# A change to a kernel

A Trainium2 kernel in raw Bass. Each change is traced through the code before it is run; then its result is given, and at the end why.

## The inputs

From the reference program:

~~~python
D_MODEL = 1024
BATCH = 1
SEQ = 256
DEPTH = 2
GRID_W = 64
CTX_LEN = 256
EPS = 1e-6
N_HEADS = 8
HEAD_DIM = 64
V_DIM = 2 * HEAD_DIM
QK_W = N_HEADS * 2 * HEAD_DIM
ATTN_W = N_HEADS * V_DIM
ROPE_HALF = HEAD_DIM // 2
ROPE_BASE = 10000.0
Q_BLOCK = 128
POOL_SIZES = (2, 4, 8, 16)
N_POOL_GROUPS = 4
POOL_W = D_MODEL
POOL_G = POOL_W // N_POOL_GROUPS
CONV_W = D_MODEL
CONV_K = 3
N_BRANCH = 3
N_MOD = 6
N_KEYS = 128
N_EXPERTS = N_KEYS * N_KEYS
PEER_HEADS = 8
PEER_TOPK = 16
PEER_QDIM = 256
PEER_HALF = PEER_QDIM // 2
PEER_CHUNK = 128
Q_OFF = 0
K_OFF = Q_OFF + QK_W
V_OFF = K_OFF + QK_W
POOL_OFF = V_OFF + ATTN_W
CIN_OFF = POOL_OFF + POOL_W
CB_OFF = CIN_OFF + CONV_W
CC_OFF = CB_OFF + CONV_W
GATE_OFF = CC_OFF + CONV_W
IN_W = GATE_OFF + N_BRANCH * D_MODEL
PLE_DIM = 256
MIX_WIDTH = D_MODEL
RET_HEAD_DIM = 128
RET_HEADS = (MIX_WIDTH // 2) // RET_HEAD_DIM
RET_WIDTH = RET_HEADS * RET_HEAD_DIM
MOBA_HEAD_DIM = 128
MOBA_WIDTH = MOBA_HEADS * MOBA_HEAD_DIM
def setup_inputs(seed=0):
    out = dict(first_inputs(seed))
    for name, value in second_inputs(seed + 1).items():
        if name != "x":
            out[name + "_2"] = value
    return out
def setup_inputs(seed=0):
    import zlib
    import numpy as np
    out = dict(_drawn_inputs(seed))
    spreads = {}
    factors = {'q_norm_g': 5.734,
     'k_norm_g': 5.631,
     'lam_vecs': 2.861,
     'attn_norm_g': 4.069,
     'pool_scale': 3.441,
     'norm_g_2': 2.954,
     'ret_norm_g_2': 6.261,
     'q_norm_g_2': 8.0,
     'k_norm_g_2': 8.0,
     'ple_norm_g_2': 15.82}
    for name, (base, spread) in spreads.items():
        noise = np.random.default_rng([zlib.crc32(name.encode()), seed]).standard_normal(out[name].shape)
        drawn = base * np.exp(spread * noise) if base else spread * noise
        out[name] = __import__('jax').numpy.asarray(drawn.astype(out[name].dtype))
    for name, factor in factors.items():
        out[name] = (out[name] * factor).astype(out[name].dtype)
    return out
~~~

## The kernel

This version passes the check below. Parts that the changes do not touch are left out, as marked.

~~~python
import itertools
import math
from contextlib import ExitStack
import numpy as np
import concourse.bass as bass
from concourse import mybir
F32 = mybir.dt.float32
U32 = mybir.dt.uint32
ALU = mybir.AluOpType
ACT = mybir.ActivationFunctionType
AX_X = mybir.AxisListType.X
P = 128
BANK = 512
D = 1024
KC = D // P
SEQ = 256
NT = 2
N_HEADS, HEAD_DIM = 8, 64
# ... lines 19 to 23 left out
PEER_HEADS, TOPK = 8, 16
STEPS = 2 * PEER_HEADS
RING, LAG = 16, 2
RING_BESIDE = 10
TAKEN, TAKEN_FROM = 4, 430
EARLY = (0, 1, 2)
# ... lines 30 to 35 stand in the diff
WIDER_FROM = 440
RET_HEADS = 4
AHEAD_GATES, AHEAD_BLOCKS = 4, 6
# ... lines 39 to 49 left out
class Signal:
    def __init__(self, sem, counts, step):
        self.sem, self.counts, self.step, self.n = sem, counts, step, 0
    def inc(self, ins, *key):
        self.n += self.step
        ins.then_inc(self.sem, self.step)
        if key:
            self.counts.put(key, self.n)
        return self.n
class Lane:
# ... lines 60 to 65 left out
    def inc(self, ins, *key):
        self.last = self.ops.inc(ins, *key)
    def until(self, signal, value):
        if self.passed.get(signal, 0) < value:
            self.e.wait_ge(signal.sem, value)
            self.passed[signal] = value
    def wait_ge(self, of, *key):
        signal = of.ops if isinstance(of, Lane) else of
        self.until(signal, signal.counts.at(key))
# ... lines 75 to 79 left out
    def mark(self, *key):
        self.ops.counts.put(key, max(self.ops.n, 1))
# ... lines 82 to 86 left out
        for first, last, program in sides:
# ... lines 88 to 91 left out
    for slot in main:
# ... lines 93 to 96 left out
class Kernel:
    def __init__(self, nc, ctx, counts, dram):
        self.nc, self.d, self.counts = nc, dram, counts
        def signal(name, step):
            return Signal(ctx.enter_context(nc.semaphore(name)), counts, step)
        self.pe = Lane("pe", nc.tensor, signal("pe_ops", 1))
        self.act = Lane("act", nc.scalar, signal("act_ops", 1))
        self.dve = Lane("dve", nc.vector, signal("dve_ops", 1))
        self.pool = Lane("pool", nc.gpsimd, signal("pool_ops", 1))
        self.sp = Lane("sp", nc.sync, signal("sp_ops", 1))
        self.engines = (self.pe, self.act, self.dve, self.pool)
        self.w_in = [signal(f"weights_landed{s}", 16) for s in range(4)]
        self.row_in = [signal(f"row_landed{s}", 16) for s in range(6)]
        self.start_in = signal("start_landed", 16)
        self.ctx_in = signal("ctx_landed", 16)
        self.c_in = signal("c_landed", 16)
        self.bmod_in = signal("b_mod_landed", 16)
        self.gain_in = signal("gain_landed", 16)
        self.lam_in = signal("lam_landed", 16)
        self.taps_in = signal("taps_landed", 16)
        self.band_in = signal("band_landed", 16)
# ... lines 118 to 123 stand in the diff
        self.mods_out = [signal(f"mods_stored{g}", 16) for g in range(3)]
        self.proj_out = signal("proj_stored", 16)
        self.conv_out_sem = signal("conv_stored", 16)
        self.gate_in = [signal(f"gate_rows_landed{c}", 16) for c in range(2)]
        self.gathered = [signal(f"gathered{s}", 16) for s in range(RING)]
        self.w_release, self.mod_slot = [None] * 4, {}
# ... lines 130 to 138 left out
        self.merged = sb("merged", 4, D)
# ... lines 140 to 143 left out
        self.tmp = sb("tmp", 4, BANK)
        self.ident = sb("ident", P)
        self.rope = sb("rope", 2, 4, 32)
        self.small = sb("small", 640)
        self.tmp2 = sb("tmp2", 4, BANK)
        self.mrow = sb("mrow", BANK)
        self.smallu = sb("smallu", 96, dt=U32)
        self.ps = ctx.enter_context(nc.psum_tensor("ps", [P, 8, BANK], F32))
        self.minus_half = self.small[:, 0:1]
# ... lines 153 to 158 stand in the diff
        return self.big[:, tile, 3 * D:4 * D]
    def end(self, lane, stage):
        lane.mark("end", stage, lane.name)
# ... lines 162 to 164 left out
    def load_w(self, sp, s, parts, release, *key):
        if self.w_release[s]:
            sp.wait_ge(self.pe, *self.w_release[s])
        for dst, src in parts[:-1]:
            self.w_in[s].inc(sp.e.dma_start(dst, src))
        self.w_in[s].inc(sp.e.dma_start(*parts[-1]), "w", *key)
        self.w_release[s] = release
    def wk(self, s, kc=KC):
        return self.w[s][:, 0:kc * BANK].rearrange("p (k n) -> p k n", k=kc)
    def load_row(self, sp, i, row, *key, dst=None):
        n = row.shape[-1]
        dst = self.bc[:, i, 0:n] if dst is None else dst
        self.row_in[i].inc(sp.e.dma_start(dst, row.broadcast_to((P, n))), "row", *key)
    def linear_load(self, sp, name, c, source, kc=KC, last=0):
        self.load_w(sp, c % 2, [(self.wk(c % 2, kc), source(c))], (name, "mm", c, last), name, c)
    def linear_sp(self, sp, name, chunks, source, kc=KC, last=0):
        for c in range(chunks):
            self.linear_load(sp, name, c, source, kc, last)
    def linear_pe(self, pe, name, lhs, tiles, chunks, out, kc=KC, rows=P, flip=0, guard=None, beside=None):
        nb = len(tiles)
        for c in range(chunks):
            s = c % 2
            pe.wait_ge(self.w_in[s], "w", name, c)
            for i, tile in enumerate(tiles):
                b = (c + flip) % 2 * nb + i
# ... lines 190 to 193 left out
                for k in range(kc):
                    ins = pe.e.matmul(self.ps[0:rows, b, :], lhs(k, tile), self.wk(s, kc)[:, k, :], start=k == 0, stop=k == kc - 1)
# ... lines 196 to 230 left out
    def norm_dve(self, dve, name, tiles, dst, slots, modulated):
# ... lines 232 to 244 left out
        for i, tile in enumerate(tiles):
# ... lines 246 to 252 left out
        dve.mark(name, "normed")
# ... lines 254 to 263 left out
        dve.inc(dve.x.scalar_tensor_tensor(out=gain, in0=scale, scalar=1.0, in1=gain, op0=ALU.add, op1=ALU.mult))
# ... lines 265 to 271 left out
    def expert_norm_dve(self, dve, name, tile):
# ... lines 273 to 277 left out
        dve.inc(dve.x.scalar_tensor_tensor(out=out, in0=self.h[:, tile, :], scalar=s, in1=gain, op0=ALU.mult, op1=ALU.mult))
        dve.inc(dve.x.tensor_tensor(out, out, shift, ALU.add), name, "normed", tile)
        if tile:
            dve.mark(name, "normed")
    def start_sp(self, sp):
        d = self.d
        self.mods_start_sp(sp)
        self.mod_load(sp, 0, 0)
        self.mod_load(sp, 1, 1)
# ... lines 287 to 289 left out
        self.mod_load(sp, 2, 2)
        self.mod_load(sp, 3, 3)
    def start_pool(self, pool):
        pool.inc(pool.e.iota(self.smallu[:, 64:80], pattern=[[1, TOPK]], base=0, channel_multiplier=0), "iota")
# ... lines 294 to 299 stand in the diff
    def mod_place(self, n):
        return slice((1 + n % 3) * P, (2 + n % 3) * P)
    def mods_start_sp(self, sp):
        self.c_in.inc(sp.e.dma_start(self.small[:, 32:48].rearrange("p (k s) -> p k s", s=2), self.d["c_cols"]), "c")
        self.bmod_in.inc(sp.e.dma_start(self.ident[:, :], self.d["ident"]))
        self.bmod_in.inc(sp.e.dma_start(self.small[:, 416:432], self.d["norm1_cols"]))
        self.bmod_in.inc(sp.e.dma_start(self.mrow[0:96, 0:P], self.d["b_mod"].rearrange("l (c n) -> (l c) n", n=P)), "b_mod")
# ... lines 307 to 312 stand in the diff
                sp.wait_ge(self.mods_out[(12 * l + c) % 3], "mods", 12 * l + c)
# ... lines 314 to 330 stand in the diff
        picked = self.ident[0:98, :].rearrange("p (g s) -> p g s", g=4)[:, :, 0:2]
        pe.wait_ge(self.act, "mod copied", n)
        ins = pe.e.matmul(self.ps[:, 6 + n % 2, P:P + 8], self.mrow[0:98, self.mod_place(n)], picked, start=True, stop=True)
        pe.inc(ins, "mod turned", n)
    def mod_out_act(self, act, n):
        l, c, at = n // 12, n % 12, self.mod_place(n)
        act.wait_ge(self.pe, "mod", n)
        if n >= 3:
            if (n - 3) % 12 < 4:
                act.wait_ge(self.pe, "mod turned", n - 3)
            else:
                act.wait_ge(self.mods_out[n % 3], "mods", n - 3)
        act.inc(act.e.copy(self.mrow[0:98, at], self.ps[0:98, 6 + n % 2, 0:P]), "mod copied", n)
        if 0 < c < 4:
            self.mod_column_act(act, n - 1)
        elif c >= 4:
            act.wait_ge(act, "mod copied", n)
            for g in range(4):
                stored = act.e.dma_start(self.d["mods"][l][:, c * BANK + g * P:c * BANK + (g + 1) * P], self.mrow[32 * g:32 * g + 2, at])
                self.mods_out[n % 3].inc(stored, *(("mods", n) if g == 3 else ()))
    def mod_column_act(self, act, n):
        first = 32 * (n // 12) + 8 * (n % 12)
        act.wait_ge(self.pe, "mod turned", n)
        act.inc(act.e.copy(self.mcol[:, first:first + 8], self.ps[:, 6 + n % 2, P:P + 8]), "mod column", n)
    def mod_columns_dve(self, dve, l):
        scale = self.mcol[:, 32 * l + 16:32 * l + 32].rearrange("p (k s) -> p k s", s=2)
        gain = self.small[:, 416 + 8 * l:424 + 8 * l].unsqueeze(2).broadcast_to((P, KC, 2))
        dve.wait_ge(self.bmod_in, "b_mod")
        dve.wait_ge(self.act, "mod column", 12 * l + 3)
        dve.inc(dve.x.scalar_tensor_tensor(out=scale, in0=scale, scalar=1.0, in1=gain, op0=ALU.add, op1=ALU.mult), "mod gain", l)
    def rstd_dve(self, dve, name, tiles, dst):
        n = len(tiles)
# ... lines 363 to 366 left out
        for i, tile in enumerate(tiles):
            dve.inc(dve.x.tensor_scalar(dst(i), self.h[:, tile, :], self.small[:, 8 + i:9 + i], None, ALU.mult), name, "scaled", i)
    def modulated_pe(self, pe, name, src, n):
        for k in range(KC):
            for t in range(n):
                if not k:
                    pe.wait_ge(self.dve, name, "scaled", t)
                ins = pe.e.transpose(self.ps[:, k, t * P:(t + 1) * P], src(t)[:, k * P:(k + 1) * P], self.ident[:, :])
            pe.inc(ins, name, "turn", k)
    def modulated(self, lane, name, l, streams, dst):
        for k in range(lane is self.dve, KC, 2):
            lane.wait_ge(self.pe, name, "turn", k)
            lane.wait_ge(self.dve, "mod gain", l)
# ... lines 380 to 414 left out
    def first_modulated(self, lane, stream, ks):
        for k in ks:
# ... lines 417 to 419 left out
            lane.wait_ge(self.dve, "mod gain", 0)
# ... lines 421 to 440 left out
    def mod_dve(self, dve):
        cT, sg = self.small[:, 32:48], self.small[:, 64:80]
# ... lines 443 to 449 left out
    def norm_rope_dve(self, dve, l, tile, scratch):
# ... lines 451 to 459 left out
        dve.inc(dve.x.tensor_tensor(qk, qk, ss.unsqueeze(2).broadcast_to((P, 32, 64)), ALU.mult))
        gg = g.rearrange("p (a d) -> p a d", a=2).unsqueeze(2).broadcast_to((P, 2, 16, 64))
        dve.inc(dve.x.tensor_tensor(qk4, qk4, gg, ALU.mult))
        self.rotate_dve(dve, qk, self.rope[:, 0, tile, :], self.rope[:, 1, tile, :], 32, 32, sq)
    def k_norm_dve(self, dve, l, tile, scratch):
# ... lines 465 to 471 left out
        dve.inc(dve.x.tensor_tensor(k, k, ss.unsqueeze(2).broadcast_to((P, 16, 64)), ALU.mult))
        dve.inc(dve.x.tensor_tensor(k, k, self.small[:, 192:256].unsqueeze(1).broadcast_to((P, 16, 64)), ALU.mult))
# ... lines 474 to 478 left out
    def norm_rope_pool(self, pool, l, tile):
# ... lines 480 to 482 left out
        pool.inc(pool.e.tensor_tensor(ss, ss, self.minus_half.broadcast_to((P, n)), ALU.pow), "rope", l, tile, "rstd")
    def rotate_dve(self, dve, x, cos, sin, segs, half, scratch):
        x1, x2 = x[:, :, 0:half], x[:, :, half:2 * half]
        c = cos.unsqueeze(1).broadcast_to((P, segs, half))
        s = sin.unsqueeze(1).broadcast_to((P, segs, half))
# ... lines 488 to 496 left out
    def columns(self, name, l, c):
        return self.d[name][l, c].rearrange("p (k n) -> p k n", n=BANK)
    def w_cols(self, l, first):
# ... lines 500 to 512 stand in the diff
        return 2 if tile < 2 else 4
    def conv_sp(self, sp, l, beside):
        self.taps_in.inc(sp.e.dma_start(self.small[:, 288:312].rearrange("p (k t) -> p k t", t=3), self.d["conv_w"][l]), "taps", l)
        for c in range(KC):
            s = c % 2
            view = self.w[s][:, 0:3 * D].rearrange("p (k g n) -> p k g n", k=KC, g=3)
# ... lines 519 to 524 stand in the diff
            view = self.w[s][:, 0:3 * D].rearrange("p (k g n) -> p k g n", k=KC, g=3)
            pe.wait_ge(self.w_in[s], "w", "conv", l, c)
            if c > 1:
                pe.wait_ge(self.dve, "conv", l, "out", c - 2)
            for g in (2, 0, 1):
                for k in range(KC):
                    ins = pe.e.matmul(self.ps[:, 3 * s + g, 0:n], view[:, k, g, :], self.xT[:, k, 0:n], start=k == 0, stop=k == KC - 1)
                pe.inc(ins, "conv", l, "mm", c, g)
            beside(c)
    def conv_act(self, act, l, n, beside):
        for c in range(KC):
            s = c % 2
            act.wait_ge(self.pe, "conv", l, "mm", c, 2)
            if c > 1:
                act.wait_ge(self.dve, "conv", l, "out", c - 2)
            act.inc(act.e.copy(self.tmp2[:, s, 0:n], self.ps[:, 3 * s + 2, 0:n]), "conv", l, "c gate", c)
            beside(c)
    def conv_dve(self, dve, l, streams):
# ... lines 543 to 548 left out
        for c in range(KC):
# ... lines 550 to 553 left out
            dve.wait_ge(self.act, "conv", l, "c gate", c)
            dve.wait_ge(self.pe, "conv", l, "mm", c, 1)
# ... lines 556 to 559 left out
            dve.inc(dve.x.tensor_tensor(self.bb[:, c * BANK:c * BANK + n], self.tmp2[:, 2 + s, 0:n], self.ps[:, 3 * s + 1, 0:n], ALU.mult),
                    "conv", l, "out", c)
            if c % 2:
                self.heads_norm_dve(dve, l, c // 2, self.tmp)
    def gated_sp(self, sp, l, branch, product, beside=None):
        name = ("gated", l, branch)
        n = 2
        for c in range(2):
            s = 0 if product == "conv" else c
            self.load_w(sp, s, [(self.wk(s), self.w_cols(l, GATE_OFF + branch * D + c * BANK))], (name, "gate", c, n - 1), name, "gate", c)
            if beside:
                beside(2 * c)
            if product == "conv":
                self.load_w(sp, 1, [(self.wk(1), self.columns("conv_out_w", l, c))], (name, "product", c, n - 1), name, "product", c)
            if beside:
                beside(2 * c + 1)
        if product == "pool":
            self.load_w(sp, 2, [(self.pool_w(), self.d["pool_w"][l].rearrange("p (g k n) -> p g k n", g=4, k=2))],
                        (name, "product", 1, n - 1), name, "product", 0)
# ... lines 579 to 582 left out
    def gated_pe(self, pe, l, branch, tiles, product, beside=None):
        name, n = ("gated", l, branch), len(tiles)
        for c in range(2):
            s = 0 if product == "conv" else c
            pe.wait_ge(self.w_in[s], "w", name, "gate", c)
# ... lines 588 to 596 left out
            for i, tile in enumerate(tiles):
# ... lines 598 to 601 left out
                if product == "conv":
                    pe.wait_ge(self.w_in[1], "w", name, "product", c)
# ... lines 604 to 607 left out
                else:
                    pe.wait_ge(self.w_in[2], "w", name, "product", 0)
# ... lines 610 to 618 left out
    def gated_act(self, act, l, branch, tiles, product, beside=None):
# ... lines 620 to 630 left out
    def gated_dve(self, dve, l, branch, tiles, product, first, scale_row=None, beside=None):
# ... lines 632 to 656 left out
    def pool_pe(self, pe, l, streams, project):
        tiles = list(range(2 * streams))
# ... lines 659 to 671 left out
    def pool_act(self, act, l, streams, project):
        tiles = list(range(2 * streams))
# ... lines 674 to 704 left out
    def att_pe(self, pe, l):
        units, key = self.att_units(), ("att", l)
        nu, total = len(units), len(units) * N_HEADS // 2
# ... lines 708 to 754 left out
    def att_act(self, act, l):
        units, key = self.att_units(), ("att", l)
        nu, total = len(units), len(units) * N_HEADS // 2
# ... lines 758 to 794 left out
    def att_dve(self, dve, l):
        units = self.att_units()
        nu = len(units)
        bank = lambda n: 2 * ((n + 2) % 4)
# ... lines 799 to 809 left out
        key, total = ("att", l), len(units) * N_HEADS // 2
# ... lines 811 to 846 left out
    def att_norm_pool(self, pool, l):
        ss = self.small[:, 256:264]
        for tile in range(2):
            pool.wait_ge(self.dve, "att norm", l, tile, "mean")
            pool.inc(pool.e.tensor_tensor(ss, ss, self.minus_half.broadcast_to((P, 8)), ALU.pow), "att norm", l, tile, "rstd")
    def residual_sp(self, sp, name, weight, l, last):
        self.linear_sp(sp, name, 2, lambda c: self.columns(weight, l, c), last=last)
    def tile_squares_act(self, act, name, tile):
        junk = self.tmp[:, 0:2, :].rearrange("p a b -> p (a b)")
# ... lines 856 to 874 left out
    def tile_turn_pe(self, pe, name, tile):
        for half in range(2):
            for j in range(4):
                k = 4 * half + j
                ins = pe.e.transpose(self.ps[:, 4 + 2 * tile + half, j * P:(j + 1) * P], self.norm_row(name, tile)[:, k * P:(k + 1) * P], self.ident[:, :])
# ... lines 880 to 885 left out
    def tile_product_pe(self, pe, name, c, tile):
        pe.wait_ge(self.w_in[c % 2], "w", name, c)
        for k in range(KC):
            ins = pe.e.matmul(self.ps[:, 2 * tile + c % 2, :], self.lhs(k, tile), self.wk(c % 2)[:, k, :], start=k == 0, stop=k == KC - 1)
# ... lines 890 to 892 left out
    def layer0_sp(self, sp):
        self.linear_load(sp, "q0", 0, lambda c: self.w_cols(0, c * BANK), last=1)
        self.ctx_in.inc(sp.e.dma_start(self.h[:, 2:4, :], self.d["ctx"].rearrange("b (t p) d -> p (b t) d", p=P)), "ctx rows")
# ... lines 896 to 911 stand in the diff
        self.pool_scale_sp(sp, 0)
        self.gated_sp(sp, 0, 1, "pool")
        self.after(sp, "pooled0")
        self.att_sp(sp, 0)
        self.mix_sp(sp, 0)
    def mix_sp(self, sp, l):
        self.gated_sp(sp, l, 0, None)
        self.first_q_in.inc(sp.e.dma_start(self.first_w(), self.columns("peer_wq", l, 0)[:, :, 0:2 * P]), "first wq", l)
        self.after(sp, ("att", l))
        self.mods_stored(sp, l, range(2, 6))
        self.load_row(sp, 0, self.mod_row(l, 0)(2), "gate2", l, 0)
# ... lines 923 to 928 stand in the diff
        return self.big[:, 1, 2 * D:4 * D].rearrange("p (k t) -> p k t", k=KC)
    def layer0_pe(self, pe):
        pe.wait_ge(self.bmod_in, "b_mod")
        pe.wait_ge(self.dve, "c silu")
        for n in range(3):
            self.mod_pe(pe, n)
        self.first_turn_pe(pe, 0, range(KC))
        self.mod_pe(pe, 3)
        self.mod_turn_pe(pe, 3)
        lhs = self.first_lhs(pe)
        def between_q(c, i):
            if (c, i) == (1, 0):
                self.first_turn_pe(pe, 1, range(4))
            elif (c, i) == (1, 1):
                self.first_turn_pe(pe, 1, range(4, KC))
# ... lines 944 to 961 stand in the diff
        self.after(pe, "convolved0")
        self.pool_pe(pe, 0, 1, True)
        self.end(pe, "pooled0")
# ... lines 965 to 968 left out
    def mix_turn_pe(self, pe, l, tile):
        pe.wait_ge(self.dve, ("gated", l, 0), "merge", 1, tile)
        for half in range(2):
            for j in range(4):
                k = 4 * half + j
                ins = pe.e.transpose(self.ps[:, 4 + 2 * tile + half, j * P:(j + 1) * P], self.merged[:, tile, k * P:(k + 1) * P], self.ident[:, :])
            pe.inc(ins, f"mT{l}", "turn", 2 * tile + half)
    def mix_product_pe(self, pe, l, tile, c):
        pe.wait_ge(self.w_in[c], "w", f"mix{l}", c)
        pe.wait_ge(self.act, ("gated", l, 0), "tanh", c, tile)
        pe.wait_ge(self.act, f"mT{l}", "turned", 2 * tile + 1)
        for k in range(KC):
            ins = pe.e.matmul(self.ps[:, 2 * tile + c, :], self.mixT()[:, k, tile * P:(tile + 1) * P], self.wk(c)[:, k, :],
                              start=k == 0, stop=k == KC - 1)
        pe.inc(ins, f"mix{l}", "mm", c, tile)
    def mix_pe(self, pe, l):
        name = ("gated", l, 0)
        self.after(pe, ("att", l))
        for tile in range(2):
            for c in range(2):
                pe.wait_ge(self.w_in[c], "w", name, "gate", c)
                for k in range(KC):
                    ins = pe.e.matmul(self.ps[:, 2 * tile + c, :], self.lhs(k, tile), self.wk(c)[:, k, :], start=k == 0, stop=k == KC - 1)
# ... lines 992 to 1000 left out
    def layer0_act(self, act):
        for n in range(2):
            self.mod_out_act(act, n)
        act.wait_ge(self.start_in, "start")
        self.first_norm_act(act, 0)
        for n in range(2, 4):
            self.mod_out_act(act, n)
        self.mod_column_act(act, 3)
# ... lines 1009 to 1011 left out
        def between_q(c, i):
            if c == 0 and i == 1:
                self.mod_out_act(act, 4)
                self.first_modulated(act, 1, range(4))
            elif c == 1 and i == 0:
                self.first_modulated(act, 1, range(4, KC))
            elif c == 1:
                self.mod_out_act(act, 5)
        for c in range(2):
            for i in range(2):
                act.wait_ge(self.pe, "q0", "mm", c, i)
                act.inc(act.e.copy(self.big[:, i, c * BANK:(c + 1) * BANK], self.ps[:, c * 2 + i, :]), "q0", "out", c, i)
# ... lines 1024 to 1032 stand in the diff
        self.after(act, "convolved0")
        self.pool_act(act, 0, 1, True)
        self.end(act, "pooled0")
# ... lines 1036 to 1044 left out
    def gate0_at(self, tile, c):
        return self.tmp[:, (0 if tile else 2) + c, :]
# ... lines 1047 to 1052 left out
    def mix_act(self, act, l):
# ... lines 1054 to 1057 left out
        self.mix_turned_act(act, l, 0)
        self.gate0_act(act, l, 1, 1)
        self.mix_turned_act(act, l, 1)
# ... lines 1061 to 1072 stand in the diff
        self.gated_dve(dve, 0, 2, [0, 1], "conv", True)
        self.end(dve, "convolved0")
        self.after(dve, "convolved0")
# ... lines 1076 to 1090 left out
    def mix_residual_dve(self, dve, l, tile, c):
        cols = slice(c * BANK, (c + 1) * BANK)
        hh, t = self.h[:, tile, cols], self.tmp[:, tile, :]
# ... lines 1094 to 1096 left out
    def mix_dve(self, dve, l):
        self.att_norm_dve(dve, l)
        dve.mark("att normed", l)
# ... lines 1100 to 1167 left out
    def band1_pe(self, pe):
# ... lines 1169 to 1172 left out
        pe.wait_ge(self.act, "mod copied", 20)
# ... lines 1174 to 1185 left out
    def layer1_pe(self, pe):
# ... lines 1187 to 1192 left out
        pe.wait_ge(self.w_in[0], "w", self.gated1(1), "product", 0)
# ... lines 1194 to 1276 left out
    def ahead_prep_sp(self, sp):
# ... lines 1278 to 1281 left out
        sp.wait_ge(self.dve, "ctx", "conv", "all")
# ... lines 1283 to 1297 left out
    def ahead_modulated(self, lane, turn):
        lane.wait_ge(self.dve, "mod gain", 1)
# ... lines 1300 to 1331 left out
    def ahead_gate_pe(self, pe):
        for g in range(AHEAD_BLOCKS):
            xT = self.aheadT() if g < AHEAD_GATES else self.ahead_convT()
            yield self.ahead_at(KC + g, 0)
            pe.wait_ge(self.w_in[g % 2], "w", "ahead gate", g)
# ... lines 1337 to 1368 left out
    def ahead_pe(self, pe):
        xT, place = self.aheadT(), self.ahead_place()
        proj_w, conv_w = self.ahead_w()
        for turn in range(KC):
            yield self.ahead_at(turn, 0)
            pe.wait_ge(self.w_in[0], "w", "ahead proj", turn)
# ... lines 1375 to 1384 left out
            pe.wait_ge(self.w_in[1], "w", "ahead conv", turn)
# ... lines 1386 to 1394 left out
    def ahead_act(self, act):
        place = self.ahead_place()
        for turn in range(KC):
# ... lines 1398 to 1409 left out
            act.wait_ge(self.pe, "ahead", "conv", turn, 2)
# ... lines 1411 to 1414 left out
    def ahead_dve(self, dve):
# ... lines 1416 to 1419 left out
        for turn in range(KC):
            yield self.ahead_at(turn, 36 / 40)
            dve.wait_ge(self.act, "ahead", "c gate", turn)
            dve.wait_ge(self.pe, "ahead", "conv", turn, 0)
# ... lines 1424 to 1429 left out
            dve.wait_ge(self.pe, "ahead", "conv", turn, 1)
            dve.inc(dve.x.tensor_tensor(self.ahead_convT()[:, turn, :], y, place[1], ALU.mult), "ahead", "convolved", turn)
    def side_plan(self, name, stages, first, last):
        total = sum(time for _, time, _ in stages)
        plan, at, n = {"emptied": []}, first, 0
        for stage, time, by in stages:
# ... lines 1436 to 1440 left out
    def slot(self, name, stage, share, lag=0):
# ... lines 1442 to 1454 left out
    def side_linear_sp(self, sp, name, stage, chunks, source, slots=(0, 1)):
# ... lines 1456 to 1458 left out
    def side_linear_pe(self, pe, name, stage, chunks, lhs, slots=(0, 1), first=0, n_all=None):
        n_all = n_all or 2 * chunks
        for c in range(chunks):
            s = slots[c % 2]
            for i in range(2):
                n = first + 2 * c + i
                for k in range(KC):
                    if k % 2 == 0:
                        yield self.slot(name, stage, (n + k / KC) / n_all)
                    if k == 0:
                        pe.wait_ge(self.w_in[s], "w", name, stage, c)
                        bank = self.side_take(pe, name, stage, n)
                    ins = pe.e.matmul(self.ps[:, bank, :], lhs(k, i), self.wk(s)[:, k, :], start=k == 0, stop=k == KC - 1)
                pe.inc(ins, name, stage, c, i)
    def side_copied_act(self, act, name, stage, chunks, dst, n_all=None):
# ... lines 1474 to 1489 left out
    def side_gated_pe(self, pe, name, stage, product, lhs, turned, ready=None):
        parts = 2 if product else 1
        for c in range(2):
            s = {None: c, "conv": 0, "pool": 1}[product]
            for i in range(2):
                n = 2 * parts * c + i
                for k in range(KC):
                    if k % 2 == 0:
                        yield self.slot(name, stage, (n + k / KC) / (4 * parts))
                    if k == 0:
                        pe.wait_ge(self.w_in[s], "w", name, stage, "gate", c)
                        bank = self.side_take(pe, name, stage, n)
                    ins = pe.e.matmul(self.ps[:, bank, :], lhs(k, i), self.wk(s)[:, k, :], start=k == 0, stop=k == KC - 1)
                pe.inc(ins, name, stage, "gate", c, i)
            for i in range(2 if product else 0):
# ... lines 1505 to 1508 left out
                if product == "conv":
                    for k in range(KC):
                        if k % 2 == 0:
                            yield self.slot(name, stage, (n + k / KC) / 8)
                        if k == 0:
                            pe.wait_ge(self.w_in[1], "w", name, stage, "product", c)
                            bank = self.side_take(pe, name, stage, n)
                        ins = pe.e.matmul(self.ps[:, bank, :], turned(k)[:, i * P:(i + 1) * P], self.wk(1)[:, k, :], start=k == 0, stop=k == KC - 1)
                else:
                    yield self.slot(name, stage, n / 8)
                    pe.wait_ge(self.w_in[0], "w", name, stage, "product", 0)
                    bank = self.side_take(pe, name, stage, n)
# ... lines 1521 to 1539 left out
    def side_gated_dve(self, dve, name, stage, product, sg, merged, src, first, scale_row=None):
# ... lines 1541 to 1565 left out
    def side_conv_pe(self, pe, name, stage, rhs):
        for c in range(KC):
            s = c % 2
            view = self.w[s][:, 0:3 * D].rearrange("p (k g n) -> p k g n", k=KC, g=3)
            for j, g in enumerate((2, 0, 1)):
                n = 3 * c + j
                for k in range(KC):
                    if k % 4 == 0:
                        yield self.slot(name, stage, (n + k / KC) / 24)
                    if k == 0:
                        pe.wait_ge(self.w_in[s], "w", name, stage, c)
                        bank = self.side_take(pe, name, stage, n)
# ... lines 1578 to 1605 left out
    def side_band_pe(self, pe, name, stage, src, band):
        for cc in range(KC):
            yield self.slot(name, stage, cc / KC)
            bank = self.side_take(pe, name, stage, cc)
# ... lines 1610 to 1617 left out
    def ctx_views(self):
        flat = self.big[:, :, :].rearrange("p a n -> p (a n)")
        early = flat[:, 12288:14336]
        tmp = self.tmp[:, :, :].rearrange("p a b -> p (a b)")
# ... lines 1622 to 1657 left out
    def ctx_pe(self, pe):
# ... lines 1659 to 1673 left out
        for n in range(4):
# ... lines 1675 to 1677 left out
            bank = self.side_take(pe, name, "turn", n)
# ... lines 1679 to 1685 left out
    def ctx_act(self, act):
# ... lines 1687 to 1701 left out
        for n in range(4):
# ... lines 1703 to 1706 left out
            bank = self.side_bank(name, "turn", n)
# ... lines 1708 to 1740 left out
        dve.inc(dve.x.scalar_tensor_tensor(out=gain, in0=scale, scalar=1.0, in1=gain, op0=ALU.add, op1=ALU.mult))
# ... lines 1742 to 1787 left out
    def ctx_att_pe(self, pe):
        name, v = "ctx", self.ctx_views()
        cols = lambda head: slice(head * P, (head + 1) * P)
        def turn_qk(head):
            if head == 0:
                pe.wait_ge(self.dve, name, "q normed")
            bank = self.side_take(pe, name, "att", 3 * head)
# ... lines 1795 to 1798 left out
        def scores(u):
            head, i = u // 2, u % 2
            bank = self.side_take(pe, name, "att", 3 * head + 1 + i)
# ... lines 1802 to 1809 left out
        def turn(u):
            bank = self.side_bank(name, "att", 3 * (u // 2) + 1 + u % 2)
# ... lines 1812 to 1815 left out
        def output(u):
            bank = self.side_bank(name, "att", 3 * (u // 2) + 1 + u % 2)
# ... lines 1818 to 1833 left out
    def ctx_att_act(self, act):
        name, v = "ctx", self.ctx_views()
        bank = lambda u: self.side_bank(name, "att", 3 * (u // 2) + 1 + u % 2)
# ... lines 1837 to 1867 left out
    def ctx_att_dve(self, dve):
        name, v = "ctx", self.ctx_views()
        lam = self.small[:, 80:84]
        for u in range(16):
            i = u % 2
            m, e, bank = v["m"][i], v["e"][i], self.side_bank(name, "att", 3 * (u // 2) + 1 + i)
# ... lines 1874 to 1965 left out
        first = 4
# ... lines 1967 to 1972 left out
    def peer_sp(self, sp, l, stream, row):
# ... lines 1974 to 1982 left out
        if stream:
            sp.wait_ge(self.dve, "peer00", "summed", 1)
# ... lines 1985 to 1994 left out
    def peer_pe(self, pe, l, stream):
# ... lines 1996 to 2005 left out
        def query(n):
            i, t0, t1 = items[n]
            c, g = i // 4, i % 4
            if stream or n > 1:
                pe.wait_ge(self.w_in[c % 2], "w", name, c)
# ... lines 2011 to 2020 left out
        def scores(step):
# ... lines 2022 to 2024 left out
            if step:
                pe.wait_ge(self.dve, name, "ranked", step - 1)
            if step >= 3 and step % 2:
                pe.wait_ge(self.dve, name, "eidxT", step // 2 - 1)
            elif step >= 4:
                pe.wait_ge(self.dve, name, "diag", step // 2 - 2)
# ... lines 2031 to 2078 left out
        for at, (kind, e) in enumerate(self.peer_order()):
            yield at
            part, n = e // PART, e % PART
            if kind == "u":
# ... lines 2083 to 2090 left out
                step, k = e // TOPK, e % TOPK
# ... lines 2092 to 2099 left out
            if n == 1:
                pe.wait_ge(self.dve, name, "diag", part)
                if part == 4:
                    pe.wait_ge(self.dve, name, "summed", 0)
                if stream and not part:
                    pe.wait_ge(self.dve, "peer00", "summed", 1)
# ... lines 2106 to 2130 left out
    def early_pe(self, pe, j, k):
        c = EARLY[j]
        s = self.in2_slot(0, c)
        if not k:
            pe.wait_ge(self.act, "x2T0", "turned", 1)
            pe.wait_ge(self.w_in[s], "w", "in20", c)
        ins = pe.e.matmul(self.ps[:, self.early_bank(j), :], self.early_x()[:, k, :], self.wk(s)[:, k, :], start=k == 0, stop=k == KC - 1)
# ... lines 2138 to 2147 left out
    def peer_act(self, act, l, stream):
# ... lines 2149 to 2181 left out
        for at, (kind, e) in enumerate(self.peer_order()):
            yield at
            if kind == "u":
# ... lines 2185 to 2188 left out
                if stream and e == 6:
                    act.wait_ge(self.dve, "peer00", "summed h", 1)
# ... lines 2191 to 2200 left out
                if l and e == 162:
                    act.wait_ge(self.dve, name, "summed h", 0)
# ... lines 2203 to 2208 left out
    def gate_exp_act(self, act, name, p, step):
        act.wait_ge(self.dve, name, "gate max", step)
# ... lines 2211 to 2219 left out
    def route_dve(self, dve, l, name, p, step):
        tile, cols = step // PEER_HEADS, slice(step % PEER_HEADS * TOPK, step % PEER_HEADS * TOPK + TOPK)
        dve.wait_ge(self.pe, name, "scores", step)
# ... lines 2223 to 2251 left out
        dve.wait_ge(self.act, name, "gate exp", step)
# ... lines 2253 to 2262 left out
        dve.inc(dve.x.scalar_tensor_tensor(out=g2, in0=g2, scalar=1.0, in1=x, op0=ALU.add, op1=ALU.mult), name, "weights", part)
# ... lines 2264 to 2276 left out
        for to, at in ((0, P // 2), (P // 2, 0)):
            rows = slice(at, at + P // 2)
            dve.inc(dve.x.tensor_tensor(t[to:to + P // 2, BANK:D], self.ps[rows, 3, :], self.bc[rows, 0, BANK:D], ALU.mult))
        dve.mark(name, "summed", tile)
# ... lines 2281 to 2284 left out
    def peer_dve(self, dve, l, stream):
# ... lines 2286 to 2301 left out
        for at, (kind, e) in enumerate(self.peer_order()):
# ... lines 2303 to 2307 left out
            tile, part, step, k = e // P, e // PART, e // TOPK, e % TOPK
# ... lines 2309 to 2359 left out
        elif e in (18, 19):
# ... lines 2361 to 2419 left out
        self.bias = self.big[:, 2, 2048:4096]
# ... lines 2421 to 2427 left out
    def second_setup_pe(self, pe):
        pe.wait_ge(self.tables_in, "flip")
# ... lines 2430 to 2433 left out
    def second_setup_act(self, act):
        b4 = self.bias.rearrange("p (h q k) -> p h q k", h=4, q=2)
        for qt in range(2):
            for a in range(2):
                act.wait_ge(self.pe, "bias mm", qt, a)
                act.inc(act.e.copy(b4[:, 2 * a:2 * a + 2, qt, :], self.ps[:, 4 + 2 * qt + a, :].rearrange("p (h k) -> p h k", h=2)), "bias", qt, a)
    def second_setup_pool(self, pool):
        b4 = self.bias.rearrange("p (h q k) -> p h q k", h=4, q=2)
        for qt in range(2):
            pool.wait_ge(self.act, "bias", qt, 1)
# ... lines 2444 to 2447 left out
        first = turn * 2048 + part * 1024 + s * BANK
# ... lines 2449 to 2486 left out
        first = [(0, 0), (1, 0), (0, 1), (1, 1), (2, 0), (2, 1)] if i else [(0, 1), (1, 1), (2, 1)]
        return first + [(c, t) for c in range(3, 8) for t in range(2)]
    def in2_pe(self, pe, i, c, t):
        s = self.in2_slot(i, c)
        pe.wait_ge(self.w_in[s], "w", f"in2{i}", c)
# ... lines 2492 to 2494 left out
    def second_first_pe(self, pe):
# ... lines 2496 to 2498 left out
        pe.wait_ge(self.act, "bias", 1, 1)
# ... lines 2500 to 2890 left out
        sp = self.sp
# ... lines 2892 to 3047 left out
~~~

## The check

Each version is built for the chip and then run in the instruction-level simulator with its race detector on. The run must end, and the outputs must be finite and agree with the reference within bounds. A version can fail by a data race, a semaphore race, a deadlock, NaN or inf, wrong values, a read of memory that it has not written, or a refusal by the build. The simulator fills memory that was never written with NaN and refuses most reads of bytes that still belong to an earlier tile.

## Change 1, to the kernel above

~~~diff
--- before.py
+++ after.py
@@ -30,6 +30,7 @@
 EARLY_FROM, EARLY_PACE = 224, 1.2
 IN2_SLOTS = (0, 1, 3, 0, 1, 3, 0, 1)
 QUERY_PACE, QUERY_PACE_1 = 1.6, 2.0
+SUMMED = range(6, 16)
 AHEAD_TURN, AHEAD_GATE = 24, 14
 PART, PARTS = 32, 8
 EARLY_Q, PREP_AT = (484, 486, 488, 491, 495), (21, 24)
@@ -118,6 +119,7 @@
         self.keys_in = signal("keys_landed", 16)
         self.first_q_in = signal("first_query_weights_landed", 16)
         self.ahead_in = signal("ahead_landed", 16)
+        self.bias_in = signal("mod_bias_landed", 16)
         self.tables_in = signal("tables_landed", 16)
         self.p_in = signal("p_landed", 16)
         self.stored = signal("stored", 16)
@@ -153,6 +155,7 @@
         self.root_2_pi = self.small[:, 1:2]
         self.iota = self.small[:, 48:64]
         self.mcol = self.small[:, 320:384]
+        self.ones = [self.small[:, 85 - i:87 - i] for i in range(2)]
     def side_lanes(self):
         return [e.beside() for e in (self.pe, self.act, self.dve, self.pool, self.sp)]
     def ba(self, tile):
@@ -294,6 +297,8 @@
     def start_dve(self, dve):
         dve.inc(dve.e.memset(self.minus_half, -0.5))
         dve.inc(dve.e.memset(self.root_2_pi, ROOT))
+        dve.inc(dve.e.memset(self.small[:, 84:87], 0.0))
+        dve.inc(dve.x.memset(self.small[:, 85:86], 1.0))
         dve.inc(dve.e.memset(self.ps[:, 6:8, 0:P], 0.0))
         dve.wait_ge(self.pool, "iota")
         dve.inc(dve.e.tensor_copy(self.iota, self.smallu[:, 64:80]))
@@ -307,6 +312,42 @@
     def mod_load(self, sp, n, slot):
         self.mod_slot[n] = slot
         self.load_w(sp, slot, [(self.wk(slot), self.columns("w_mod", n // 12, n % 12))], ("mod", n), "mod", n)
+    def summed_slot(self, n):
+        return 2 + (n + 1) % 2
+    def mod_bias(self, n):
+        return self.tmp[:, 2 + n % 2, :]
+    def mod_sum(self, n):
+        return self.merged[:, n % 4, :].rearrange("p (s n) -> p s n", s=2)
+    def summed_load(self, sp, n):
+        l, c = divmod(n, 12)
+        if n - 2 in SUMMED:
+            sp.wait_ge(self.dve, "mod summed", n - 2)
+        else:
+            sp.wait_ge(self.dve, "mod bias room")
+        self.bias_in.inc(sp.e.dma_start(self.mod_bias(n)[0:1, :], self.d["b_mod"][l:l + 1, c * BANK:(c + 1) * BANK]), "bias", n)
+        self.mod_load(sp, n, self.summed_slot(n))
+    def summed_mods_dve(self, dve):
+        cT = self.small[:, 32:48]
+        for n in SUMMED:
+            slot, total = self.summed_slot(n), self.mod_sum(n)
+            w = self.wk(slot)
+            if n - 4 in SUMMED:
+                dve.wait_ge(self.pe, "mod", n - 4)
+            dve.wait_ge(self.w_in[slot], "w", "mod", n)
+            dve.wait_ge(self.bias_in, "bias", n)
+            for k in range(KC):
+                for i in range(2):
+                    engine = dve.e if i else dve.x
+                    dve.inc(engine.scalar_tensor_tensor(out=total[:, i, :], in0=w[:, k, :], scalar=cT[:, 2 * k + i:2 * k + i + 1],
+                                                        in1=total[:, i, :] if k else self.mod_bias(n), op0=ALU.mult, op1=ALU.add))
+            dve.mark("mod summed", n)
+    def summed_pe(self, pe, n):
+        pe.wait_ge(self.dve, "mod summed", n)
+        for i in range(2):
+            for g in range(4):
+                ins = pe.e.matmul(self.ps[32 * g:32 * g + 2, 6 + n % 2, 0:P], self.ones[i], self.mod_sum(n)[:, i, g * P:(g + 1) * P],
+                                  start=i == 0, stop=i == 1)
+        pe.inc(ins, "mod", n)
     def mods_stored(self, sp, l, rows):
         for r in rows:
             for c in (2 * r, 2 * r + 1):
@@ -314,17 +355,20 @@
     def mod_pe(self, pe, n):
         cT, slot, bank = self.small[:, 32:48], self.mod_slot[n], 6 + n % 2
         w = self.wk(slot)
-        pe.wait_ge(self.w_in[slot], "w", "mod", n)
         if n >= 2:
             pe.wait_ge(self.act, "mod column" if (n - 2) % 12 < 4 else "mod copied", n - 2)
-        for k in range(KC):
+        if n in SUMMED:
+            self.summed_pe(pe, n)
+        else:
+            pe.wait_ge(self.w_in[slot], "w", "mod", n)
+            for k in range(KC):
+                for g in range(4):
+                    pe.e.matmul(self.ps[32 * g:32 * g + 2, bank, 0:P], cT[:, 2 * k:2 * k + 2], w[:, k, g * P:(g + 1) * P], start=k == 0, stop=False)
             for g in range(4):
-                pe.e.matmul(self.ps[32 * g:32 * g + 2, bank, 0:P], cT[:, 2 * k:2 * k + 2], w[:, k, g * P:(g + 1) * P], start=k == 0, stop=False)
-        for g in range(4):
-            m = 4 * n + g
-            ins = pe.e.matmul(self.ps[32 * g:32 * g + 2, bank, 0:P], self.ident[0:96, m:m + 1].broadcast_to((96, 2)), self.mrow[0:96, 0:P],
-                              start=False, stop=True)
-        pe.inc(ins, "mod", n)
+                m = 4 * n + g
+                ins = pe.e.matmul(self.ps[32 * g:32 * g + 2, bank, 0:P], self.ident[0:96, m:m + 1].broadcast_to((96, 2)), self.mrow[0:96, 0:P],
+                                  start=False, stop=True)
+            pe.inc(ins, "mod", n)
         if 0 < n % 12 < 4:
             self.mod_turn_pe(pe, n - 1)
     def mod_turn_pe(self, pe, n):
@@ -500,13 +544,15 @@
         return self.columns("w_in", l, first // BANK)
     def conv_cols(self, l, c):
         return self.d["w_conv"][l, c].rearrange("p (k g n) -> p k g n", g=3, n=P)
-    def project_act(self, act, name, tiles, first, chunks, flip=0, beside=None):
+    def project_act(self, act, name, tiles, first, chunks, flip=0, beside=None, between=None):
         nb = len(tiles)
         for c in range(chunks):
             for i, tile in enumerate(tiles):
                 at = (first(tile) + c) * BANK
                 act.wait_ge(self.pe, name, "mm", c, i)
                 act.inc(act.e.copy(self.big[:, tile, at:at + BANK], self.ps[:, (c + flip) % 2 * nb + i, :]), name, "out", c, i)
+                if between:
+                    between(c, i)
             if beside:
                 beside(c)
     def kv_chunk(self, tile):
@@ -519,6 +565,16 @@
             self.load_w(sp, s, [(view, self.conv_cols(l, c))],
                         ("conv", l, "mm", c, 1), "conv", l, c)
             beside(c)
+    def conv_mod_pe(self, pe, c):
+        if c < 2:
+            self.mod_pe(pe, 14 + c)
+        elif c == 2:
+            self.mod_turn_pe(pe, 15)
+    def conv_mod_act(self, act, c):
+        if c < 2:
+            self.mod_out_act(act, 14 + c)
+        elif c == 2:
+            self.mod_column_act(act, 15)
     def conv_pe(self, pe, l, n, beside):
         for c in range(KC):
             s = c % 2
@@ -896,16 +952,21 @@
         self.mod_load(sp, 4, 2)
         self.linear_load(sp, "q0", 1, lambda c: self.w_cols(0, c * BANK), last=1)
         kv = lambda c: self.linear_load(sp, "kv0", c, lambda c: self.w_cols(0, (2 + c) * BANK), last=3)
+        self.summed_load(sp, 6)
         kv(0)
         self.mod_load(sp, 5, 2)
         kv(1)
-        self.mod_load(sp, 6, 2)
+        for n in (7, 8, 9):
+            self.summed_load(sp, n)
         kv(2)
+        for n in (10, 11, 12):
+            self.summed_load(sp, n)
         kv(3)
-        self.mod_load(sp, 7, 2)
         self.norm_rope_sp(sp, 0)
-        self.conv_sp(sp, 0, lambda c: c and self.mod_load(sp, 7 + c, 2))
-        self.gated_sp(sp, 0, 2, "conv", lambda step: step or self.mod_load(sp, 15, 2))
+        for n in (13, 14):
+            self.summed_load(sp, n)
+        self.conv_sp(sp, 0, lambda c: c or self.summed_load(sp, 15))
+        self.gated_sp(sp, 0, 2, "conv")
         self.linear_sp(sp, "pool0", 2, lambda c: self.w_cols(0, POOL_OFF + c * BANK), last=1)
         self.after(sp, "convolved0")
         self.band_sp(sp, 0)
@@ -923,6 +984,14 @@
         self.expert_rows_sp(sp, l, f"norm2{l}0")
         self.keys_in.inc(sp.e.dma_start(self.peer_views()["keys"], self.d["keysT"][l]), f"peer{l}0", "keys")
         self.residual_sp(sp, f"mix{l}", "w_out", l, 1)
+    def kv_mod(self, c, i):
+        return 6 + c // 2 * 4 + i
+    def kv_mod_pe(self, pe, c, i):
+        pe.wait_ge(self.act, "kv0", "out", c - 1, 2 + i % 2)
+        self.mod_pe(pe, self.kv_mod(c, i))
+    def kv_mod_act(self, act, c, i):
+        if c % 2:
+            self.mod_out_act(act, self.kv_mod(c, i))
     def first_w(self):
         return self.big[:, 2, 0:2 * D].rearrange("p (k n) -> p k n", k=KC)
     def mixT(self):
@@ -944,18 +1013,18 @@
         self.linear_pe(pe, "q0", lhs, [0, 1], 2, self.act, guard=between_q, beside=lambda c: self.mod_pe(pe, 4 + c))
         pe.wait_ge(self.act, "q0", "out", 1, 1)
         pe.wait_ge(self.dve, "norm01", "modulated", KC - 1)
-        mod_in = {(0, 2): 4, (0, 3): 5, (2, 2): 6}
+        mod_in = {(0, 2): 4, (0, 3): 5, (2, 2): 8, (2, 3): 9}
         def bank_empty(c, i):
             if (c, i) in mod_in:
                 pe.wait_ge(self.act, "mod copied", mod_in[c, i])
+            if c % 2 and i:
+                self.kv_mod_pe(pe, c, i - 1)
         def between(c):
             if c % 2:
-                pe.wait_ge(self.act, "kv0", "out", c - 1, 3)
-                self.mod_pe(pe, 6 + c // 2)
+                self.kv_mod_pe(pe, c, 3)
         self.linear_pe(pe, "kv0", lhs, [0, 1, 2, 3], 4, self.act, flip=1, guard=bank_empty, beside=between)
         pe.wait_ge(self.act, "kv0", "out", 3, 3)
-        self.conv_pe(pe, 0, SEQ, lambda c: self.mod_pe(pe, 8 + c))
-        self.mod_turn_pe(pe, 15)
+        self.conv_pe(pe, 0, SEQ, lambda c: self.conv_mod_pe(pe, c))
         pe.wait_ge(self.dve, "conv", 0, "out", KC - 1)
         self.gated_pe(pe, 0, 2, [0, 1], "conv")
         self.end(pe, "convolved0")
@@ -1024,9 +1093,8 @@
                 between_q(c, i)
         act.wait_ge(self.dve, "norm01", "modulated", KC - 1)
         act.inc(act.x.copy(self.ctx_views()["early"], self.xT[:, :, SEQ:2 * SEQ]))
-        self.project_act(act, "kv0", [0, 1, 2, 3], self.kv_chunk, 4, flip=1, beside=lambda c: c % 2 and self.mod_out_act(act, 6 + c // 2))
-        self.conv_act(act, 0, SEQ, lambda c: self.mod_out_act(act, 8 + c))
-        self.mod_column_act(act, 15)
+        self.project_act(act, "kv0", [0, 1, 2, 3], self.kv_chunk, 4, flip=1, between=lambda c, i: self.kv_mod_act(act, c, i))
+        self.conv_act(act, 0, SEQ, lambda c: self.conv_mod_act(act, c))
         act.wait_ge(self.dve, "rope done", 0)
         self.gated_act(act, 0, 2, [0, 1], "conv")
         self.end(act, "convolved0")
@@ -1061,12 +1129,14 @@
         self.expert_norm_act(act, l, 0)
     def layer0_dve(self, dve):
         dve.wait_ge(self.start_in, "start")
+        dve.inc(dve.x.memset(self.tmp[:, 2:4, :], 0.0), "mod bias room")
         self.first_scaled_dve(dve, 0)
         self.mod_columns_dve(dve, 0)
         self.first_modulated(dve, 0, range(KC))
         dve.wait_ge(self.ctx_in, "ctx rows")
         self.first_scaled_dve(dve, 1)
         self.first_modulated(dve, 1, range(KC))
+        self.summed_mods_dve(dve)
         dve.wait_ge(self.act, "kv0", "out", 3, 3)
         self.conv_dve(dve, 0, 1)
         dve.mark("rope done", 0)
~~~

### Trace

1. The hunks in order.
- `SUMMED = range(6, 16)` names ten modulation chunks.
- `bias_in` is one new DMA semaphore.
- `self.ones` views `small` columns 84 to 86.
- `start_dve` writes those columns.
- The helper hunk adds `summed_slot` (w slots 2 and 3), `mod_bias` (`tmp` rows 2 and 3), `mod_sum` (`merged` rows 0 to 3), `summed_load`, `summed_mods_dve` and `summed_pe` (PSUM banks 6 and 7).
- `mod_pe` branches on `SUMMED`.
- `project_act` gains `between`.
- `conv_mod_pe` and `conv_mod_act` place chunks 14 and 15 in the convolution.
- `layer0_sp` reorders the loads.
- `kv_mod` places chunks 6 to 13 in the odd kv chunks.
- `layer0_pe`, `layer0_act` and `layer0_dve` call the new helpers, and `tmp[:, 2:4, :]` is zeroed under `"mod bias room"`.

2. Do the `ones` operands hold what the matmul needs? Columns 84:87 become 0, then column 85 becomes 1 through `dve.x`. For i=0 the view 85:87 is [1, 0]; for i=1 the view 84:86 is [0, 1]. Output row 0 therefore gets the partition sum of `total[:, 0]`, and row 1 that of `total[:, 1]`. PE waits on `"mod summed"`, a later count of the same DVE lane, so the memsets precede the read. The printed neighbour `lam` stops at column 83; other users of 84 to 86 are not printed.

3. Is the accumulation sound with i outermost and g inside? `start=i == 0` runs for g = 0..3 at partitions 0, 32, 64, 96, then i=1 adds. The Trainium skill's PSUM page says `first_mm` clears bits over the bank times the quadrants written. Four distinct quadrants do not clear one another, and each i=1 matmul finds its bits set. Row 0 gets an added 0 and row 1 gets its sum onto 0. The arithmetic holds.

4. Is the bias added exactly once? `mod_bias(n)[0:1, :]` fills partition 0 only, and the other partitions are zero from the memset. At k=0, `in1` is that row, so the column sum contains the bias once per sample. Each i uses `cT[:, 2 * k + i:...]`, a [P, 1] scalar. Operands are all fp32 in SBUF from partition 0, legal for VectorE. The k chain writes and rereads `total[:, i, :]`. `dve.x` at i=0 appears to wait for the lane's previous operation, which covers both the k-1 writes. Lines 75 to 79, where `x` would be defined, are left out.

5. Is `merged` reused safely? Chunk n uses row n % 4, and chunk 10 waits `"mod", 6` before overwriting row 2. The last trip, n=15, waits `"mod", 11`. That reuse closes on `dve.wait_ge(self.pe, "mod", n - 4)`.

6. The single `bias_in`: can two DMAs be in flight? `summed_load(6)` and `summed_load(7)` both take the else branch (4 and 5 are not in `SUMMED`) and wait only on `"mod bias room"`. Between them SP issues kv(0), mod 5 and kv(1), none of which waits for bias 6 to land. DVE then waits `bias_in` at 16 for chunk 6 while chunk 7's sixteen increments may also be arriving. The Trainium skill's DMA page warns of this: two DMAs in flight on one semaphore can fill each other's count. It is a possible semaphore race. It depends on how far DVE lags SP.

7. Can the SP order deadlock? Slots by `2 + (n + 1) % 2`: 6→3, 7→2, 8→3, 9→2, 10→3, 11→2, 12→3, 13→2, 14→3, 15→2. `load_w` first executes `sp.wait_ge(self.pe, *self.w_release[s])`, and `mod_load` sets the release to `("mod", n)`.
 First trips: load 6 waits PE mod 3; load 7 waits PE mod 5, done in the q0 `beside`. Load 8 waits mod 6, load 9 waits mod 7.

8. Where does PE issue those? `kv_mod(c, i)` is `6 + c // 2 * 4 + i`: chunk 1 gives 6, 7, 8, 9 and chunk 3 gives 10, 11, 12, 13. Mod 6 is called from `bank_empty(1, 1)`, within kv chunk 1. The kv(1) load precedes loads 7, 8 and 9 on SP, so PE reaches mods 6 and 7 without them blocking each other. Mod 8 needs load 8, which needs mod 6, already issued. Mod 9 needs load 9, which needs mod 7. This group closes.

9. The middle group: after `kv(2)`, SP runs `for n in (10, 11, 12)`, and only then `kv(3)`. Load 10 waits mod 8 and load 11 waits mod 9, both in chunk 1, so both pass. Load 12 goes to slot 3, whose release is now `("mod", 10)`. SP therefore stops on PE's count after mod 10. PE issues mod 10 from `kv_mod_pe(pe, 3, 0)`, called when `bank_empty(3, 1)` runs. That lies inside chunk 3 of `linear_pe`, whose first line is `pe.wait_ge(self.w_in[s], "w", name, c)` with c=3.

10. Does anything else supply that weight? `kv` is the only loader of `("kv0", 3)`, and `kv(3)` stands after the loop on the same SP stream. PE waits for kv0 chunk 3; SP, stopped before issuing it, waits for PE mod 10. The pe semaphore cannot reach that count by other increments, since PE executes in order and the earlier total is smaller. No timing avoids it. The `summed_load(12)` bias DMA before it, gated by `"mod summed", 10`, does go out, because DVE sums chunk 10 after load 10 and mod 6; only the weight wait blocks.

11. Remaining places. ACT's copy of mod 9 follows `out` (1, 3), and PE's guards for (2, 2) and (2, 3) wait mods 8 and 9, matching banks 6 and 7 with flip=1. The guard for (3, 1) waits `out` (2, 2), in bank 6, before mod 10 uses bank 6. The convolution uses banks 0 to 5 and leaves 6 and 7 to mods 14 and 15. `tmp` rows 2 and 3 are last read by chunks 14 and 15, before `conv_dve`.

12. Weighing: the cycle between SP's load 12 and PE's kv chunk 3 holds on every schedule. The shared `bias_in` count is a second fault, earlier in the run but dependent on timing and on how the detector treats one queue. The forecast is a run that never ends, with a semaphore race as the main alternative.

Verdict before the run: it deadlocks (chance of passing: 3 in 100).

### Result

The version failed with a semaphore race.

~~~text
SemaphoreRace: SP (I-76) increments semaphore 126:mod_bias_landed from 16 to 32 and is not ordered after DVE (I-9483)'s wait for it >= 16, which can be met by SP (I-67) (incremented it to 16) and also by this update: on hardware the wait may pass after either.
~~~

## Trying a fix

Step 6 named it: SP I-67 is bias 6 (count 16), I-76 bias 7 (32), and DVE I-9483 waits for 16. One semaphore per `tmp` row orders bias n behind `"mod summed", n - 2`. Steps 9 and 10's cycle remains, so load 12 follows `kv(3)`.

~~~diff
--- before.py
+++ after.py
@@ -120,5 +120,5 @@
         self.first_q_in = signal("first_query_weights_landed", 16)
         self.ahead_in = signal("ahead_landed", 16)
-        self.bias_in = signal("mod_bias_landed", 16)
+        self.bias_in = [signal(f"mod_bias_landed{s}", 16) for s in range(2)]
         self.tables_in = signal("tables_landed", 16)
         self.p_in = signal("p_landed", 16)
@@ -325,5 +325,5 @@
         else:
             sp.wait_ge(self.dve, "mod bias room")
-        self.bias_in.inc(sp.e.dma_start(self.mod_bias(n)[0:1, :], self.d["b_mod"][l:l + 1, c * BANK:(c + 1) * BANK]), "bias", n)
+        self.bias_in[n % 2].inc(sp.e.dma_start(self.mod_bias(n)[0:1, :], self.d["b_mod"][l:l + 1, c * BANK:(c + 1) * BANK]), "bias", n)
         self.mod_load(sp, n, self.summed_slot(n))
     def summed_mods_dve(self, dve):
@@ -335,5 +335,5 @@
                 dve.wait_ge(self.pe, "mod", n - 4)
             dve.wait_ge(self.w_in[slot], "w", "mod", n)
-            dve.wait_ge(self.bias_in, "bias", n)
+            dve.wait_ge(self.bias_in[n % 2], "bias", n)
             for k in range(KC):
                 for i in range(2):
@@ -960,7 +960,8 @@
             self.summed_load(sp, n)
         kv(2)
-        for n in (10, 11, 12):
+        for n in (10, 11):
             self.summed_load(sp, n)
         kv(3)
+        self.summed_load(sp, 12)
         self.norm_rope_sp(sp, 0)
         for n in (13, 14):
~~~

Bias 8 increments its semaphore only after DVE has summed chunk 6, hence after the wait for bias 6; every later pair repeats that. Load 12 now waits for `"mod", 10` with kv chunk 3 already issued, so PE can reach it. One more semaphore is taken. Left-out lines remain the main risk: waits in `norm_rope_sp` ahead of load 13, and other uses of `tmp`, `merged` and `small` columns 84 to 86. A pass is likelier than not. Chance of passing: 77 in 100.

The patched version passed the check.

The pass confirms that the race is gone and that the run ends; no chip ran it. The deadlock was never reported, and moving load 12 was not tested alone. "One semaphore per `tmp` row orders bias n" is inexact: `summed_load` already had that wait, which became enough once the counters were split. This cures the fault and keeps all ten summed chunks; load 12 is merely issued after `kv(3)`. The forecast's risks in left-out lines were guesses.

## Why change 1 failed

Where DMAs share one semaphore and a wait on it is not already met by increments that its engine knows have landed, an increment that the wait did not count is safe only when ordered after that wait or after the increments it counted; the detector applies this rule whatever the timing. Before the change the bias rows came once into `mrow`, and the `"b_mod"` wait counts every printed DMA on `bmod_in`, so the printed lines leave no increment on it uncounted. On a chip the count of 16 alone does not show that bias 6 has landed; no run shows whether a stale or partial row is added.

The trace in hindsight. Step 6 found the fault, but its "It depends on how far DVE lags SP" treated it as a timing matter, and step 12 repeats that with "dependent on timing and on how the detector treats one queue". The checker asks only whether an order exists, and the `else` branch shows none. Step 12 then ranked the later deadlock above it, although it calls the race "earlier in the run". SP issues `summed_load(7)` before `kv(2)`, while the stall needs load 12, after `kv(2)`; the report could come before the stall.

Steps 9 and 10 stand on the printed lines, though no run reported that deadlock.

Step 6 also missed that the printed waits leave the gap between every neighbouring pair of loads, not just 6 and 7: the bias DMA of load 8, for instance, waits only for `"mod summed"` of 6.

To carry over. When several DMAs share one semaphore, check that each increment that a wait does not count is ordered after that wait, or after the increments which that wait counts; if neither holds, and the wait is not already met by increments that its engine knows have landed, it is a semaphore race whatever the timing. When two faults are found, place both in the issuing queue's order before ranking them.
